# A change to a kernel

A Trainium2 kernel in Tile for eight cores. Each change is traced through the code before it is run; then its result is given, and at the end why.

## The inputs

From the reference program:

~~~python
D_MODEL = 1024
BATCH = 1
SEQ = 256
DEPTH = 2
N_BRANCH = 4
BRANCH_WIDTH = 256
SGU_HEADS = 4
SGU_HEAD_DIM = BRANCH_WIDTH // SGU_HEADS
SGU_CHUNK = 128
CONV_WIDTH = 3
POOL_WINDOWS = (2, 4, 8, 16)
POOL_GROUPS = len(POOL_WINDOWS)
POOL_GROUP_DIM = BRANCH_WIDTH // POOL_GROUPS
GLA_HEADS = 4
GLA_DK = 32
GLA_DV = BRANCH_WIDTH // GLA_HEADS
GLA_RANK = 16
GLA_TAU = 16.0
GLA_CHUNK = 64
D_FF = 2816
N_EXPERTS = 8
TOP_K = 2
EPS = 1e-6
A_COLS = 2 * BRANCH_WIDTH
B_COLS = 3 * BRANCH_WIDTH
C_COLS = BRANCH_WIDTH
D_COLS = 2 * GLA_HEADS * GLA_DK + 2 * GLA_HEADS * GLA_DV + GLA_RANK
G_COLS = N_BRANCH * D_MODEL
IN_COLS = A_COLS + B_COLS + C_COLS + D_COLS + G_COLS
SPLITS = (A_COLS, A_COLS + B_COLS, A_COLS + B_COLS + C_COLS, A_COLS + B_COLS + C_COLS + D_COLS)
N_DENSE = (DEPTH + 1) // 2
N_MOE = DEPTH // 2
kernel_name = "hybrid_gated_multimixer_moe_trunk"
~~~

The reference program's inputs, by name, type and shape, before any split over the cores:

~~~text
x: bfloat16 [1, 256, 1024]
norm_mix: bfloat16 [2, 1024]
w_in: bfloat16 [2, 1024, 6416]
b_gate: bfloat16 [2, 4, 1024]
sgu_w: bfloat16 [2, 4, 128, 128]
sgu_b: bfloat16 [2, 4, 128]
sgu_norm: bfloat16 [2, 256]
conv_w: bfloat16 [2, 3, 256]
conv_b: bfloat16 [2, 256]
pool_w: bfloat16 [2, 4, 64, 64]
pool_scale: bfloat16 [2, 256]
gla_wg2: bfloat16 [2, 16, 128]
gla_bg: bfloat16 [2, 128]
gla_norm: bfloat16 [2, 64]
branch_proj: bfloat16 [2, 4, 256, 1024]
w_out: bfloat16 [2, 1024, 1024]
norm_ffn: bfloat16 [2, 1024]
ffn_w1: bfloat16 [1, 1024, 2816]
ffn_w3: bfloat16 [1, 1024, 2816]
ffn_w2: bfloat16 [1, 2816, 1024]
moe_router: bfloat16 [1, 1024, 8]
moe_w1: bfloat16 [1, 8, 1024, 2816]
moe_w3: bfloat16 [1, 8, 1024, 2816]
moe_w2: bfloat16 [1, 8, 2816, 1024]
final_norm: bfloat16 [1024]
~~~

## The kernel

This version passes the check below. Parts that the changes do not touch are left out, as marked.

~~~python
import ml_dtypes
import numpy as np
import concourse.bass as bass
from concourse import mybir
BF = mybir.dt.bfloat16
HF = mybir.dt.float16
F32 = mybir.dt.float32
ACT = mybir.ActivationFunctionType
OP = mybir.AluOpType
AX = mybir.AxisListType
GROUPS = [list(range(8))]
EPS = 1e-6
SH = ("core_a", "core_b", "hbm")
S, D, F = 256, 1024, 2816
FL = F // 8
CAP = 128
A0, B0, C0, D0, G0 = 0, 512, 1280, 1536, 2320
ET = mybir.EngineType
def input_shard_spec():
    return {
        "norm_ffn": (None, SH),
        "final_norm": (SH,),
        "b_gate": (None, None, SH),
        "conv_w": (None, None, SH),
        "conv_b": (None, SH),
        "pool_scale": (None, SH),
        "sgu_norm": (None, SH),
        "branch_proj": (None, None, None, SH),
        "w_out": (None, None, SH),
        "ffn_w1": (None, None, SH),
        "ffn_w3": (None, None, SH),
        "ffn_w2": (None, SH, None),
        "moe_w1": (None, SH, None, None),
        "moe_w3": (None, SH, None, None),
        "moe_w2": (None, SH, None, None),
    }
def _tables():
    p = np.arange(128)[:, None]
    f = np.arange(128)[None, :]
    ident = (p == f).astype(np.float32)
    ones = np.ones((128, 128), np.float32)
    upper = (p <= f).astype(np.float32)
    iota = np.broadcast_to(np.arange(256)[None, :], (128, 256))
    const = np.concatenate([ident, ones, upper, iota], axis=1)
    band = np.zeros((8, 128, 2, 256), np.float32)
    for r in range(8):
        w = 2 << (r // 2)
        m = np.zeros((256, 256), np.float64)
        for a in range(256):
            n = min(a + 1, w)
            m[a - n + 1 : a + 1, a] = 1.0 / n
            m[a, a] -= 1.0
        band[r] = m.reshape(2, 128, 256).transpose(1, 0, 2)
    return const.astype(np.float16), band.astype(np.float16)
def kernel(tc, ins, outs):
    nc = tc.nc
    with tc.manual_schedule(engines={ET.SP, ET.PE, ET.Activation, ET.DVE, ET.Pool}):
        _kernel(tc, nc, ins, outs[0])
def _kernel(tc, nc, ins, out):
    const_np, band_np = _tables()
    const_d = nc.inline_tensor(const_np, name="const_tab")
    band_d = nc.inline_tensor(band_np, name="band_tab")
    sp, act, pe, dve, pool_e = nc.sync, nc.scalar, nc.tensor, nc.vector, nc.gpsimd
    def dep(a, b, sync=False):
        cls = mybir.DependencyClass.Sync if sync else mybir.DependencyClass.NoSync
        tc.add_manual_dep(a.ins, b.ins.name, mybir.DependencyInfo(cls, mybir.DependencyReason.DATA), reason="order")
    pid_s = sp.partition_id()
    pid_g = pool_e.partition_id()
    def flip(q):
        return q + 1 - (q % 2) * 2
    import contextlib
    with contextlib.ExitStack() as st:
        cpool = st.enter_context(tc.sbuf_pool(name="cpool", bufs=1))
        wpool = st.enter_context(tc.sbuf_pool(name="wpool", bufs=1))
        apool = st.enter_context(tc.sbuf_pool(name="apool", bufs=1))
        tpool = st.enter_context(tc.sbuf_pool(name="tpool", bufs=1))
        tf = st.enter_context(tc.sbuf_pool(name="tf", bufs=12))
        tb = st.enter_context(tc.sbuf_pool(name="tb", bufs=7))
        psum = st.enter_context(tc.psum_pool(name="psum", bufs=8))
        def ps(name, dtype=F32):
            return psum.tile([128, 512 if dtype == F32 else 1024], dtype, name=name, tag="ps")
        def tft(name):
            return tf.tile([128, S], F32, name=name, tag="tf")
        stream = []
        def wdma(out_, in_, window=3):
            d = sp.dma_start(out=out_, in_=in_)
            if window and len(stream) >= window:
                dep(d, stream[-window], sync=True)
            stream.append(d)
            return d
        def load_branch_w(l, window):
            w = ins["w_in"][l].rearrange("(k p) n -> p k n", p=128)
            wb = wpool.tile([128, 8, 448], BF, name=f"wb{l}", tag="wb")
            pool_e.memset(wb[:, :, 144:160], 0.0)
            def ld(a, z, src, n=None):
                wdma(wb[:, :, a:z], w[:, :, src if n is None else bass.ds(src, n)], window)
            h, own, oth = pid_s // 2, pid_s * 32, flip(pid_s) * 32
            ld(128, 144, slice(D0 + 768, D0 + 784))
# ... lines 99 to 111 left out
        def make_rep(l):
            rep = wpool.tile([128, 2, 8, 4, 32], BF, name=f"rep{l}", tag="rep")
            for j in range(2):
                src = wb[l][:, :, 192 + 32 * j : 224 + 32 * j].unsqueeze(2).broadcast_to([128, 8, 4, 32])
                (pool_e if l == 0 and j else dve).tensor_copy(rep[:, j], src)
            return rep
        def load_gate_w(l, window):
            w = ins["w_in"][l].rearrange("(k p) n -> p k n", p=128)
            wg = wpool.tile([128, 4, 8, 128], BF, name=f"wg{l}", tag="wg")
            for i in range(4):
                for j in range(2):
                    load_small(1)
                    wdma(
                        wg[:, i, 4 * j : 4 * j + 4], w[:, 4 * j : 4 * j + 4, bass.ds(pid_s * 128 + (G0 + i * D), 128)], window
                    )
            return wg
        def load_proj_w(l, window):
            wp = wpool.tile([128, 8, 128], BF, name=f"wp{l}", tag="wp")
            for i in range(4):
                wdma(wp[32 * i : 32 * i + 32], ins["branch_proj"][l, i].rearrange("(r c) n -> c r n", c=32), window)
            return wp
        def load_out_w(l, window):
            wo = wpool.tile([128, 8, 128], BF, name=f"wo{l}", tag="wo")
            v_ = ins["w_out"][l].rearrange("(k p) n -> p k n", p=128)
            for j in range(2):
                wdma(wo[:, 4 * j : 4 * j + 4], v_[:, 4 * j : 4 * j + 4], window)
            return wo
        x_tok = apool.tile([128, 2, D], BF, name="x_tok", tag="big1")
        const = cpool.tile([128, const_np.shape[1]], HF, name="const")
        sp.dma_start(out=const[:], in_=const_d[:, :])
        for n in range(2):
            sp.dma_start(out=x_tok[:, n], in_=ins["x"][0, n * 128 : n * 128 + 128])
        ident = const[:, 0:128]
        ones = const[:, 128:256]
        upper = const[:, 256:384]
        onup = const[:, 128:384].rearrange("p (a t) -> p a t", a=2)
        iota = const[:, 384:640]
        mh = cpool.tile([128, 2], F32, name="mh")
        dve.memset(mh[:], -0.5)
        warm = cpool.tile([128, 1], F32, name="warm")
        dve.memset(warm[:], 0.0)
        zer = cpool.tile([128, S], F32, name="zer")
        dve.memset(zer[:], 0.0)
        rown = cpool.tile([8, 128], BF, name="rown")
        act.dma_start(out=rown[:], in_=ins["norm_mix"][0].rearrange("(k p) -> k p", p=128))
        rowa = cpool.tile([10, 128], BF, name="rowa")
        rowb = cpool.tile([12, 128], BF, name="rowb")
        rowc = cpool.tile([5, 128], BF, name="rowc")
        wb, wg, wp, wo = [None, None], [None, None], [None, None], [None, None]
        wg2 = cpool.tile([16, 2, 32], BF, name="wg2")
        band = cpool.tile([128, 2, 256], HF, name="band")
        sgw = cpool.tile([128, 2, 128], BF, name="sgw")
        sgb = cpool.tile([1, 2, 128], BF, name="sgb")
        sgn = cpool.tile([128, 2, 32], BF, name="sgn")
        pw = cpool.tile([64, 2, 32], BF, name="pw")
        rt = cpool.tile([128, 8], BF, name="rt")
        oh8 = cpool.tile([128, 8], HF, name="oh8")
        x_own = apool.tile([128, 2, 128], BF, name="x_own")
        wg2r = cpool.tile([16, 2, 4, 32], BF, name="wg2r")
        cx = cpool.tile([128, S + 2], HF, name="cx")
        cs = cpool.tile([128, 2], F32, name="cs")
        halfc = cpool.tile([128, 2, 32], BF, name="halfc")
        ident32 = cpool.tile([128, 128], F32, name="ident32")
        ones32 = cpool.tile([128, 128], F32, name="ones32")
        gq = pool_e
        h2 = pid_g // 2
        with nc.allow_non_contiguous_dma(reason="small parameter loads"):
            gq.dma_start(out=wg2[:], in_=ins["gla_wg2"][:, :, bass.ds(h2 * 32, 32)].rearrange("l r c -> r l c"))
            for l in range(2):
# ... lines 181 to 190 left out
        wb[0] = load_branch_w(0, None)
        pool_e.tensor_copy(ident32[:], ident)
        pool_e.tensor_copy(wg2r[:], wg2[:].unsqueeze(2).broadcast_to([16, 2, 4, 32]))
        with nc.allow_non_contiguous_dma(reason="small parameter loads"):
            gq.dma_start(out=rowb[2:8, 32:64], in_=ins["conv_w"].rearrange("l i c -> (l i) c"))
            gq.dma_start(out=rowb[0:2, 32:64], in_=ins["conv_b"][:, :])
# ... lines 197 to 217 left out
        def load_small(n):
            with nc.allow_non_contiguous_dma(reason="small parameter loads"):
                for _ in range(min(n, len(small))):
                    o_, i_ = small.pop(0)
                    sp.dma_start(out=o_, in_=i_)
        sp.dma_start(out=x_own[:], in_=ins["x"][0][:, bass.ds(pid_s * 128, 128)].rearrange("(n p) d -> p n d", p=128))
        wg[0] = load_gate_w(0, 4)
        load_small(100)
        wp[0] = load_proj_w(0, 4)
        zdum = zer[:].bitcast(HF)
        def keep_warm(n):
            p = ps("pdum")
            for _ in range(n):
                pe.matmul(p[:, 0:512], zdum[:, 0:128], zdum[:, 0:512], start=True, stop=True)
        act.activation(warm[:], warm[:], ACT.Softplus)
        keep_warm(8)
        identb = cpool.tile([128, 128], BF, name="identb")
        dve.tensor_copy(identb[:], ident)
        pta = ps("pta", BF)
        pe.transpose(pta[:, 0:8], rown[:], identb[0:8, 0:8])
        g0f = cpool.tile([128, 8], F32, name="g0f")
        dve.tensor_copy(g0f[:], pta[:, 0:8])
        ss0 = cpool.tile([128, 2], F32, name="ss0")
        junk = apool.tile([128, D], BF, name="junk", tag="junk")
        act.activation(junk[:], x_tok[:, 0], ACT.Square, accum_out=ss0[:, 0:1])
        act.activation(junk[:], x_tok[:, 1], ACT.Square, accum_out=ss0[:, 1:2])
        hT = apool.tile([128, 8, S], HF, name="hT0", tag="xa")
        pts = [ps(f"pt{kk}", BF) for kk in range(2)]
# ... lines 246 to 249 left out
        for k in range(8):
            a = (k % 4) * 256
            if k >= 6:
                act.activation(hT[:, k], pts[k // 4][:, a : a + 256], ACT.Copy, scale=g0f[:, k : k + 1])
            else:
                dve.tensor_scalar(hT[:, k], pts[k // 4][:, a : a + 256], g0f[:, k : k + 1], None, OP.mult)
        def make_r(name, ss):
            r = tpool.tile([128, 6], F32, name=f"r_{name}", tag="r4")
            dve.tensor_scalar(r[:, 0:2], ss, 1.0 / D, EPS, OP.mult, OP.add)
            dve.tensor_scalar(r[:, 4:6], ss, EPS / D, EPS * EPS, OP.mult, OP.add)
            pool_e.tensor_tensor(r[:, 0:2], r[:, 0:2], mh[:], OP.pow)
            dg = tft(f"dg_{name}")
            for n in range(2):
                dve.tensor_scalar(dg[:, n * 128 : n * 128 + 128], ident32[:], r[:, n : n + 1], None, OP.mult)
            dve.tensor_tensor(r[:, 2:4], r[:, 0:2], r[:, 0:2], OP.mult)
            return r, dg
        def make_rb(name, dg):
            p = ps(f"prb_{name}")
            pe.matmul(p[:, 0:S], ones32[:], dg[:], start=True, stop=True)
            rb = tpool.tile([128, S], F32, name=f"rb_{name}", tag="rb")
            act.copy(rb[:], p[:, 0:S])
            return rb
        def allgather(name, src, f, tag=None, dtype=HF):
            ev = apool.tile([128, 8, f], dtype, name=name, tag=tag or name)
            with tc.collective(replica_groups=GROUPS, shared_outs=[ev[:]], sems=1) as cc:
                inc = cc.remote_dma_broadcast_einops(ev[:], src, remote_sem=cc.sems[0], repeat="R p f -> S p R f")
                cc.wait_inc(cc.sems[0], inc, acquire=[ev[:]])
            return ev
        def alltoall(name, part):
            ev = apool.tile([128, 8, S], HF, name=name, tag="ya")
            with tc.collective(replica_groups=GROUPS, shared_outs=[ev[:]], sems=1) as cc:
                inc = cc.remote_dma_broadcast_einops(
                    ev[:].rearrange("p r f -> p (r f)"),
                    part[:].rearrange("p r f -> p (r f)"),
                    remote_sem=cc.sems[0],
                    rearrange="R p (S f) -> S p (R f)",
                )
                cc.wait_inc(cc.sems[0], inc, acquire=[ev[:]])
            return ev
        spin = cpool.tile([128, 1], F32, name="spin")
        def norm_exchange(name, gcol, route=False):
            xg = tb.tile([128, S], HF, name=f"xg_{name}", tag="tb")
            dve.tensor_scalar(xg[:], xres[:], pf[:, gcol : gcol + 1], None, OP.mult)
            sq = tb.tile([128, S], BF, name=f"sq_{name}", tag="tb")
            act.activation(sq[:], xres[:], ACT.Square)
            w_ = 9 if route else 1
            p1 = ps(f"pss_{name}")
            p1v = p1[:, 0 : 2 * w_].rearrange("p (n e) -> p n e", n=2)
            if route:
                ptt = ps("pxt", HF)
                for n in range(2):
                    pe.matmul(p1v[:, n, 1:9], xg[:, n * 128 : n * 128 + 128], rt[:], start=True, stop=True)
                for n in range(2):
                    pe.transpose(ptt[:, n * 128 : n * 128 + 128], xg[:, n * 128 : n * 128 + 128], ident)
                xg = tpool.tile([128, 2, 128], HF, name="xtk")
                dve.tensor_copy(xg[:], ptt[:, 0:256].rearrange("p (n f) -> p n f", n=2))
            for n in range(2):
                pe.matmul(p1v[:, n, 0:1], sq[:, n * 128 : n * 128 + 128], ones[:, 0:1], start=True, stop=True)
            if not route:
                keep_warm(8)
            ss1 = tpool.tile([128, 2, w_], F32, name=f"ss1_{name}", tag="ss1")
            dve.tensor_copy(ss1[:], p1v)
            ssa = apool.tile([128, 8, 2, w_], F32, name=f"ssa_{name}", tag="ssa")
            if route:
                xa = apool.tile([128, 2, 8, 128], HF, name="xta", tag="big1")
            else:
                xa = apool.tile([128, 8, S], HF, name=f"xa_{name}", tag="xa")
            with tc.collective(replica_groups=GROUPS, shared_outs=[xa[:], ssa[:]], sems=2) as cc:
                def send_x():
                    pat = "R p n f -> S p n R f" if route else "R p f -> S p R f"
                    return cc.remote_dma_broadcast_einops(xa[:], xg[:], remote_sem=cc.sems[0], repeat=pat)
                def send_s():
                    return cc.remote_dma_broadcast_einops(ssa[:], ss1[:], remote_sem=cc.sems[1], repeat="R p n f -> S p R n f")
                if route:
# ... lines 324 to 327 left out
                    cc.wait_inc(cc.sems[0], i0, acquire=[xa[:]])
                else:
                    i0 = send_x()
                    i1 = send_s()
# ... lines 332 to 334 left out
            ss = tpool.tile([128, 2, w_], F32, name=f"ss_{name}", tag="ss")
            dve.tensor_reduce(ss[:], ssa[:].rearrange("p r n e -> p n e r"), AX.X, OP.add)
            if route:
                return xa, ss
            r, dg = make_r(name, ss[:, :, 0])
            return xa, r, dg
        scT = cpool.tile([128, 2, S], HF, name="scT")
# ... lines 342 to 344 left out
        def prep_bias():
            ptb = ps("ptb", BF)
            pe.transpose(ptb[:, 0:10], rowa[:], identb[0:10, 0:10])
            hbs = cpool.tile([128, 10], F32, name="hbs")
            dve.tensor_scalar(hbs[:, 0:2], ptb[:, 0:2], -1.0, None, OP.mult)
            dve.tensor_scalar(hbs[:, 2:10], ptb[:, 2:10], 0.5, None, OP.mult)
            return hbs
        pf = cpool.tile([128, 17], F32, name="pf")
        def prep_branch():
# ... lines 354 to 358 left out
            cd = cpool.tile([128, 6, 32], BF, name="cdiag")
# ... lines 360 to 365 left out
            t = cpool.tile([128, 2, 128], BF, name="sgwT")
            dve.tensor_tensor(
                t[:],
                ptb[:, 128:384].rearrange("p (l c) -> p l c", l=2),
                upper.unsqueeze(1).broadcast_to([128, 2, 128]),
                OP.mult,
            )
# ... lines 373 to 375 left out
        def prep_gains():
            ptb = ps("ptd", BF)
            pe.transpose(ptb[:, 0:5], rowc[:], identb[0:5, 0:5])
            dve.tensor_copy(pf[:, 12:17], ptb[:, 0:5])
        hbs = xres = None
        def mixer(l, hT, r, dg):
# ... lines 382 to 384 left out
            def tgroup(name, lhs, m):
                p = ps(name)
                for k in range(8):
                    pe.matmul(p[0:m, 0:S], lhs(k), hT[:, k], start=(k == 0), stop=(k == 7))
                return p
            def rep(j):
                return lambda k: b_rep[:, j, k].rearrange("p a c -> p (a c)")
            y = apool.tile([128, S], HF, name=f"y{l}", tag="y")
            sg = apool.tile([128, 4, S], HF, name=f"sg{l}", tag="sg")
# ... lines 394 to 398 left out
            glr = tpool.tile([16, S], HF, name=f"glr{l}", tag="glr")
# ... lines 400 to 402 left out
            pg = ps(f"pg{l}")
            pe.matmul(pg[:, 0:S], wg2r[:, l].rearrange("p a c -> p (a c)"), glr[:], start=True, stop=True)
            spl = tft(f"spl{l}")
            act.activation(spl[:], pg[:, 0:S], ACT.Softplus, scale=-1.0, bias=hbs[:, l : l + 1])
# ... lines 407 to 409 left out
            for n in range(2):
                for k in range(8):
                    pe.matmul(
                        pvv[:, n], hT[:, k, n * 128 : n * 128 + 128], b[:, k, 256:448], start=(k == 0), stop=(k == 7)
                    )
            pq = tgroup(f"pq{l}", rep(1), 128)
            cum = tft(f"cum{l}")
            dve.tensor_tensor_scan(cum[:], spl[:], zer[:], 0.0, OP.add, OP.add)
            for n in range(1, 4):
                dve.tensor_scalar(cs[32 * n : 32 * n + 32, 0:1], cum[32 * n : 32 * n + 32, 64 * n - 1 : 64 * n], -1.0 / 16, None, OP.mult)
            dve.tensor_scalar(cs[:, 1:2], cs[:, 0:1], -1.0, None, OP.mult)
            vz = tpool.tile([128, 2, 128], HF, name=f"vz{l}", tag="vz")
# ... lines 422 to 428 left out
            vq = tpool.tile([128, 2, 64], F32, name=f"vq{l}", tag="vq")
# ... lines 430 to 432 left out
            if l == 0:
                pool_e.tensor_tensor(sgn[:], sgn[:], halfc[:], OP.mult)
            dve.scalar_tensor_tensor(vq[:], vq[:], C_GG, v, OP.add, OP.mult)
            act.activation(vq[:], vq[:], ACT.Tanh, scale=C_G2 / 2)
            qdec = tft(f"qdec{l}")
            dve.scalar_tensor_tensor(qdec[:], pq[:, 0:S], 32.0**-0.5, e2[:], OP.mult, OP.mult)
            p1 = tgroup(f"p1_{l}", lambda k: b[:, k, 0:128], 128)
            gv = tpool.tile([128, 2, 64], HF, name=f"gv{l}", tag="gv")
            for n in range(2):
                act.activation(gv[:, n], pvv[:, n, 128:192], ACT.Copy, scale=r[:, 2 + n : 3 + n])
            v2 = tpool.tile([128, 2, 64], F32, name=f"v2{l}", tag="v2")
            dve.scalar_tensor_tensor(v2[:], vq[:], 1.0, v, OP.add, OP.mult)
            if l == 0:
                prep_branch()
            p1s = tft(f"p1s{l}")
            dve.tensor_tensor(p1s[:], p1[:, 0:S], rb[:], OP.mult)
            nv = tpool.tile([128, 2], F32, name=f"nv{l}", tag="nv")
            nrm = tpool.tile([128, 2], F32, name=f"nrm{l}", tag="nrm")
            jk = tpool.tile([128, 64], F32, name=f"jk{l}", tag="jk")
# ... lines 452 to 455 left out
            def gate_mm(i):
                return tgroup(f"pgate{l}_{i}", lambda k: g[:, i, k], 128)
            def gate_ev(i, p):
                gs = tft(f"gs{l}_{i}")
                dve.tensor_tensor(gs[:], p[:, 0:S], rb[:], OP.mult)
                c = 2 + 4 * l + i
                act.activation(sg[:, i], gs[:], ACT.Tanh, scale=0.5, bias=hbs[:, c : c + 1])
            pcs = []
            for n in range(4):
                pc = ps(f"pc{l}_{n}")
                pcs.append(pc)
                for s_ in range(n // 2 + 1):
                    m_ = 64 if n % 2 == 0 and s_ == n // 2 else 128
                    pe.matmul(
                        pc[0:m_, s_ * 64 : s_ * 64 + 64],
                        khat[32 * n : 32 * n + 32, s_ * 128 : s_ * 128 + m_],
                        qdec[32 * n : 32 * n + 32, 64 * n : 64 * n + 64],
                        start=True,
                        stop=True,
                        tile_position=(32 * n, 0),
                    )
            dve.tensor_tensor(scT[0:64, 0, 0:64], pcs[0][0:64, 0:64], upper[0:64, 0:64], OP.mult)
            dve.tensor_tensor(scT[:, 0, 64:128], pcs[1][:, 0:64], upper[:, 64:128], OP.mult)
            act.copy(scT[:, 0, 128:192], pcs[2][:, 0:64])
            dve.tensor_tensor(
                scT[:, :, 192:256], pcs[3][:, 0:128].rearrange("p (a t) -> p a t", a=2), onup[:, :, 64:128], OP.mult
            )
            dve.tensor_tensor(scT[0:64, 1, 128:192], pcs[2][0:64, 64:128], upper[0:64, 0:64], OP.mult)
            dve.tensor_tensor(cx[32:64, 2 : S + 2], p1s[32:64], p4s[32:64], OP.mult)
            dve.tensor_scalar(nv[:], nv[:], 1.0 / 256, EPS, OP.mult, OP.add)
            pool_e.tensor_tensor(nv[:], nv[:], mh[:], OP.pow)
            th = tft(f"th{l}")
            act.activation(th[:], p1s[:], ACT.Tanh, scale=0.5)
            pg0 = gate_mm(0)
            po = ps(f"po{l}")
            pe.matmul(po[:, 0:64], scT[:, 0, 0:128], gv[:, 0], start=True, stop=True)
            pe.matmul(po[:, 64:128], scT[:, 0, 128:256], gv[:, 0], start=True, stop=False)
            pe.matmul(po[:, 64:128], scT[:, 1, 128:256], gv[:, 1], start=False, stop=True)
            for n in range(2):
                act.activation(jk[:], po[:, n * 64 : n * 64 + 64], ACT.Square, accum_out=nrm[:, n : n + 1])
            dve.scalar_tensor_tensor(uq[0:32], uq[0:32], C_GG, p1s[0:32], OP.add, OP.mult)
            dve.scalar_tensor_tensor(nrm[:], nrm[:], 1.0 / 64, r[:, 4:6], OP.mult, OP.add)
            pool_e.tensor_tensor(nrm[:], nrm[:], mh[:], OP.pow)
            act.activation(th[0:32], uq[0:32], ACT.Tanh, scale=C_G2 / 2)
# ... lines 500 to 507 left out
            pl = tpool.tile([64, S], HF, name=f"pl{l}", tag="pl")
            act.copy(pl[:], pp[0:64, 0:S])
            vn = tpool.tile([128, 2, 32], HF, name=f"vn{l}", tag="vn")
            for n in range(2):
                dve.scalar_tensor_tensor(vn[:, n], v2[:, n, 0:32], nv[:, n : n + 1], sgn[:, l], OP.mult, OP.mult)
            dve.scalar_tensor_tensor(y[32:64], pcv[32:64, 0:S], pf[32:64, l : l + 1], p1s[64:96], OP.add, OP.mult)
            pm = ps(f"pm{l}")
            for n in range(2):
                pe.matmul(pm[0:32, n * 128 : n * 128 + 128], vn[:, n], sgwT[l], start=True, stop=False)
                pe.matmul(pm[0:32, n * 128 : n * 128 + 128], ones[0:1, 0:32], sgb[:, l], start=False, stop=True)
            ur = tft(f"ur{l}")
            dve.scalar_tensor_tensor(ur[:], th[:], 1.0, p1s[:], OP.add, OP.mult)
            on = tpool.tile([128, 2, 32], HF, name=f"on{l}", tag="on")
            for n in range(2):
                dve.tensor_scalar(on[:, n], po[:, n * 64 : n * 64 + 32], nrm[:, n : n + 1], None, OP.mult)
            pp2 = ps(f"pp2{l}")
            pe.matmul(pp2[64:96, 0:S], pw[:, l], pl[:], start=True, stop=True, tile_position=(0, 64))
            act.activation(y[64:96], pp2[64:96, 0:S], ACT.Copy, scale=pf[64:96, 8 + l : 9 + l])
            po2 = ps(f"po2{l}")
            for n in range(2):
                pe.matmul(po2[96:128, n * 128 : n * 128 + 128], on[:, n], ident, start=True, stop=True, tile_position=(0, 96))
            dve.tensor_scalar(ur[96:128], ur[96:128], pf[96:128, 10 + l : 11 + l], 0.5, OP.mult, OP.mult)
            dve.scalar_tensor_tensor(y[0:32], pm[0:32, 0:S], UFAC, ur[0:32], OP.mult, OP.mult)
# ... lines 531 to 534 left out
            for i in range(2, 4):
                dve.tensor_scalar(sg[:, i], sg[:, i], 1.0, None, OP.add)
            if l == 0:
                xres = apool.tile([128, S], F32, name="xres")
                pt = ps("ptx", BF)
                for n in range(2):
                    pe.transpose(pt[:, n * 128 : n * 128 + 128], x_own[:, n], identb[:])
                act.copy(xres[:], pt[:, 0:256])
                prep_gains()
            keep_warm(2)
# ... lines 545 to 556 left out
            mm = [tb.tile([128, S], HF, name=f"m{l}_{i}", tag="tb") for i in range(4)]
            for i in range(2, 4):
                act.copy(mm[i][:], pj[i][:, 0:S])
            for i in range(2):
                dve.scalar_tensor_tensor(mm[i][:], sg[:, i], 1.0, pj[i][:, 0:S], OP.add, OP.mult)
            for i in range(2, 4):
                dve.tensor_tensor(mm[i][:], mm[i][:], sg[:, i], OP.mult)
            dve.tensor_tensor(mm[0][:], mm[0][:], mm[1][:], OP.add)
            dve.tensor_tensor(mm[2][:], mm[2][:], mm[3][:], OP.add)
            mg = tb.tile([128, S], HF, name=f"mg{l}", tag="tb")
            dve.tensor_tensor(mg[:], mm[0][:], mm[2][:], OP.add)
            keep_warm(8)
            ma = allgather(f"ma{l}", mg[:], S, tag="ma")
            pw_ = ps(f"pwo{l}")
            for rr in range(8):
                pe.matmul(pw_[:, 0:S], wo[l][:, rr], ma[:, rr], start=(rr == 0), stop=(rr == 7))
            dve.scalar_tensor_tensor(xres[:], pw_[:, 0:S], 0.5, xres[:], OP.mult, OP.add)
        UFAC = 0.5
        w1 = wpool.tile([128, 8, FL], BF, name="w1", tag="fw1")
        w3 = wpool.tile([128, 8, FL], BF, name="w3", tag="fw3")
# ... lines 577 to 583 left out
        w2r = wpool.tile([128, 3, D], BF, name="w2r", tag="fw2")
# ... lines 585 to 587 left out
        def fload(n):
            for _ in range(min(n, len(fq))):
                wdma(*fq.pop(0))
        mw1 = wpool.tile([128, 8, F], BF, name="mw1")
        mw3 = wpool.tile([128, 8, F], BF, name="mw3")
# ... lines 593 to 596 left out
        for hf in range(2):
            for j in range(8):
                a, z = hf * 1408, hf * 1408 + 1408
                mlist.append((mw1[:, j, a:z], m1v[:, j, a:z]))
                mlist.append((mw3[:, j, a:z], m3v[:, j, a:z]))
        def mload(n):
            for _ in range(min(n, len(mlist))):
                wdma(*mlist.pop(0))
        reps = [make_rep(0), None]
# ... lines 606 to 613 left out
        def ffn_mm(i, j, m):
            w = (w1, w3)[j]
            p = ps(f"pf{i}{j}")
            for k in range(8):
                pe.matmul(p[0:m, 0:S], w[:, k, i * 128 : i * 128 + m], xa[:, k], start=(k == 0), stop=(k == 7))
            return p
        def ffn_act(i, m, pa, pb_):
            ar = tft(f"ar{i}")
            dve.tensor_tensor(ar[0:m], pa[0:m, 0:S], rb[0:m], OP.mult)
            th = tft(f"fth{i}")
            act.activation(th[0:m], ar[0:m], ACT.Tanh, scale=0.5)
            br = tft(f"br{i}")
            dve.scalar_tensor_tensor(br[0:m], pb_[0:m, 0:S], 0.5, rb[0:m], OP.mult, OP.mult)
            dve.scalar_tensor_tensor(ar[0:m], th[0:m], 1.0, ar[0:m], OP.add, OP.mult)
            av = tb.tile([128, S], HF, name=f"av{i}", tag="tb")
            dve.tensor_tensor(av[0:m], ar[0:m], br[0:m], OP.mult)
            return av
        def ffn_out(i, m, av):
            for d in range(8):
                pe.matmul(
                    pfs[d // 2][:, (d % 2) * 256 : (d % 2) * 256 + 256],
                    w2r[0:m, i, d * 128 : d * 128 + 128],
                    av[0:m],
                    start=(i == 0 and d % 2 == 0),
                    stop=(i == 2 and d % 2 == 1),
                )
# ... lines 640 to 652 left out
        fpart = apool.tile([128, 8, S], HF, name="fpart", tag="big2")
        for q in range(4):
            o_ = fpart[:, 2 * q : 2 * q + 2]
            i_ = pfs[q][:, 0:512].rearrange("p (a t) -> p a t", a=2)
            if q % 2 == 0:
                act.copy(o_, i_)
            else:
                dve.tensor_copy(o_, i_)
        wg[1] = load_gate_w(1, 3)
        wp[1] = load_proj_w(1, 3)
        wo[1] = load_out_w(1, 3)
        fin = alltoall("fin", fpart)
        act.activation(warm[:], warm[:], ACT.Softplus)
        keep_warm(8)
        po = ps("pffn")
        for rr in range(8):
            pe.matmul(po[:, 0:S], ident, fin[:, rr], start=(rr == 0), stop=(rr == 7))
        dve.tensor_tensor(xres[:], xres[:], po[:, 0:S], OP.add)
        xa, r, dg = norm_exchange("m1", 13)
        mload(100)
        mixer(1, xa, r, dg)
        xta, lgs = norm_exchange("f1", 15, route=True)
        mw2 = []
        for i, t in enumerate(("mw2_0", "mw2_1", "fw1", "fw3", "fw2", "wb", "rep", "wg")):
            a, z = (i * 3, min(22, i * 3 + 3)) if t != "rep" else (18, 20)
            if t == "wg":
                a, z = 20, 22
            t = wpool.tile([128, z - a, D], BF, name=f"mw2_{i}", tag=t)
            for q in range(z - a):
                wdma(t[:, q], m2v[:, a + q])
                mw2.append(t[:, q])
        rs = tpool.tile([128, 2], F32, name="rs")
        dve.tensor_scalar(rs[:], lgs[:, :, 0], 1.0 / D, EPS, OP.mult, OP.add)
        pool_e.tensor_tensor(rs[:], rs[:], mh[:], OP.pow)
        lg = lgs[:, :, 1:9]
        lgm = tpool.tile([128, 2, 8], F32, name="lgm")
        dve.tensor_tensor(lgm[:], lg, oh8[:].unsqueeze(1).broadcast_to([128, 2, 8]), OP.mult)
        own = tpool.tile([128, 2], F32, name="own")
        dve.tensor_reduce(own[:], lgm[:], AX.X, OP.add)
        top = tpool.tile([128, 2, 8], F32, name="top")
        wk = tpool.tile([128, 2, 8], F32, name="wk")
        cmb = tpool.tile([128, 2], F32, name="cmb")
        msk = tpool.tile([128, 2], F32, name="msk")
        mskb = tpool.tile([128, 2], HF, name="mskb")
        for n in range(2):
            dve.max(top[:, n], lg[:, n, 0:8])
        dve.tensor_tensor(msk[:], own[:], top[:, :, 1], OP.is_ge)
        dve.tensor_copy(mskb[:], msk[:])
        dve.tensor_tensor(wk[:, :, 0], own[:], top[:, :, 0], OP.subtract)
        dve.tensor_tensor(wk[:, :, 1], top[:, :, 1], top[:, :, 0], OP.subtract)
        for n in range(2):
            dve.tensor_scalar(wk[:, n, 0:2], wk[:, n, 0:2], rs[:, n : n + 1], None, OP.mult)
        act.activation(wk[:, :, 2:4], wk[:, :, 0:2], ACT.Exp)
        dve.tensor_scalar(wk[:, :, 4], wk[:, :, 3], 1.0, None, OP.add)
        dve.reciprocal(wk[:, :, 4], wk[:, :, 4])
        dve.tensor_tensor(cmb[:], wk[:, :, 2], wk[:, :, 4], OP.mult)
        dve.tensor_tensor(cmb[:], cmb[:], msk[:], OP.mult)
        pos_p = ps("ppos")
        pe.matmul(pos_p[:, 0:1], upper, mskb[:, 0:1], start=True, stop=True)
        pe.matmul(pos_p[:, 1:2], ones, mskb[:, 0:1], start=True, stop=False)
        pe.matmul(pos_p[:, 1:2], upper, mskb[:, 1:2], start=False, stop=True)
        pos = tpool.tile([128, 2], F32, name="pos")
        dve.tensor_scalar(pos[:], pos_p[:, 0:2], -1.0, None, OP.add)
        sr = tpool.tile([128, 2, CAP], HF, name="sr")
        sc = tpool.tile([128, 2, CAP], HF, name="sc")
        rm = tpool.tile([128, 2], F32, name="rm")
        dve.tensor_tensor(rm[:], rs[:, 0:2], msk[:], OP.mult)
        for n in range(2):
            dve.tensor_scalar(sr[:, n], iota[:, 0:CAP], pos[:, n : n + 1], rm[:, n : n + 1], OP.is_equal, OP.mult)
            dve.tensor_scalar(sc[:, n], iota[:, 0:CAP], pos[:, n : n + 1], cmb[:, n : n + 1], OP.is_equal, OP.mult)
        he = apool.tile([128, 8, CAP], HF, name="he", tag="junk")
        xtf = xta[:].rearrange("p n r f -> p n (r f)")
        for k4 in range(2):
            pge = ps(f"pge{k4}")
            for a in range(4):
                k = k4 * 4 + a
                for n in range(2):
                    pe.matmul(
                        pge[:, a * 128 : a * 128 + 128],
                        xtf[:, n, k * 128 : k * 128 + 128],
                        sr[:, n],
                        start=(n == 0),
                        stop=(n == 1),
                    )
            o_ = he[:, k4 * 4 : k4 * 4 + 4]
            i_ = pge[:, 0:512].rearrange("p (a c) -> p a c", a=4)
            if k4 == 0:
                dve.tensor_copy(o_, i_)
            else:
                act.copy(o_, i_)
        pct = ps("pct", HF)
        for n in range(2):
            pe.transpose(pct[0:CAP, n * 128 : n * 128 + 128], sc[:, n], ident)
        cT = tpool.tile([CAP, S], HF, name="cT")
        dve.tensor_scalar(cT[:], pct[0:CAP, 0:S], 0.5, None, OP.mult)
        ae0 = apool.tile([128, 16, CAP], HF, name="ae0", tag="hT")
        ae1 = apool.tile([128, 6, CAP], HF, name="ae1")
        ae = [ae0[:, i] if i < 16 else ae1[:, i - 16] for i in range(22)]
        for i in range(22):
            pa = ps(f"pea{i}")
            for k in range(8):
                pe.matmul(pa[:, 0:CAP], mw1[:, k, i * 128 : i * 128 + 128], he[:, k], start=(k == 0), stop=(k == 7))
            pb_ = ps(f"peb{i}")
            for k in range(8):
                pe.matmul(pb_[:, 0:CAP], mw3[:, k, i * 128 : i * 128 + 128], he[:, k], start=(k == 0), stop=(k == 7))
            sl = tpool.tile([128, CAP], F32, name=f"esl{i}", tag=f"esl{i % 2}")
            act.activation(sl[:], pa[:, 0:CAP], ACT.Tanh, scale=0.5)
            dve.scalar_tensor_tensor(sl[:], sl[:], 1.0, pa[:, 0:CAP], OP.add, OP.mult)
            dve.tensor_tensor(ae[i], sl[:], pb_[:, 0:CAP], OP.mult)
        ye = apool.tile([CAP, D], HF, name="ye", tag="sg")
        py = [ps("py0"), ps("py1")]
        for i, j in [(i, j) for i in range(14) for j in range(2)] + [(i, j) for j in range(2) for i in range(14, 22)]:
            pe.matmul(py[j][0:CAP, 0:512], ae[i], mw2[i][:, j * 512 : j * 512 + 512], start=(i == 0), stop=(i == 21))
        dve.tensor_copy(ye[:, 0:512], py[0][0:CAP, 0:512])
        act.copy(ye[:, 512:1024], py[1][0:CAP, 0:512])
        part = apool.tile([128, 8, S], HF, name="part", tag="big2")
        for m2 in range(4):
            pq = ps(f"psc{m2}")
            for a in range(2):
                m = m2 * 2 + a
                pe.matmul(pq[:, a * 256 : a * 256 + 256], ye[:, m * 128 : m * 128 + 128], cT[:], start=True, stop=True)
            o_ = part[:, m2 * 2 : m2 * 2 + 2]
            i_ = pq[:, 0:512].rearrange("p (a t) -> p a t", a=2)
            if m2 % 2 == 0:
                dve.tensor_copy(o_, i_)
            else:
                act.copy(o_, i_)
        pr_all = alltoall("pr_all", part)
        keep_warm(8)
        pf_ = ps("pfin")
        for r in range(8):
            pe.matmul(pf_[:, 0:S], ident, pr_all[:, r], start=(r == 0), stop=(r == 7))
        dve.tensor_tensor(xres[:], xres[:], pf_[:, 0:S], OP.add)
        xg = tb.tile([128, S], HF, name="xgf", tag="tb")
        dve.tensor_scalar(xg[:], xres[:], pf[:, 16:17], None, OP.mult)
        sq = tb.tile([128, S], BF, name="sqf", tag="tb")
        act.activation(sq[:], xres[:], ACT.Square)
        ptx = ps("ptf", HF)
        for n in range(2):
            pe.transpose(ptx[:, n * 128 : n * 128 + 128], xg[:, n * 128 : n * 128 + 128], ident)
        pss = ps("pssf")
        for n in range(2):
            pe.matmul(pss[:, n : n + 1], sq[:, n * 128 : n * 128 + 128], ones[:, 0:1], start=True, stop=True)
        pay = tpool.tile([128, 130], F32, name="pay")
        dve.tensor_copy(pay[:, 0:128].bitcast(HF), ptx[:, 0:256])
        act.copy(pay[:, 128:130], pss[:, 0:2])
        pa_all = allgather("pa_all", pay[:], 130, tag="ma", dtype=F32)
        ssf = tpool.tile([128, 2], F32, name="ssf")
        dve.tensor_reduce(ssf[:], pa_all[:, :, 128:130].rearrange("p r n -> p n r"), AX.X, OP.add)
        rf = tpool.tile([128, 2], F32, name="rf")
        dve.tensor_scalar(rf[:], ssf[:], 1.0 / D, EPS, OP.mult, OP.add)
        pool_e.tensor_tensor(rf[:], rf[:], mh[:], OP.pow)
        ot = apool.tile([128, 2, 8, 128], BF, name="ot", tag="big1")
        dve.tensor_scalar(ot[:, 0], pa_all[:, :, 0:64].bitcast(HF), rf[:, 0:1], None, OP.mult)
        act.activation(ot[:, 1, 0:4], pa_all[:, 0:4, 64:128].bitcast(HF), ACT.Copy, scale=rf[:, 1:2])
        dve.tensor_scalar(ot[:, 1, 4:8], pa_all[:, 4:8, 64:128].bitcast(HF), rf[:, 1:2], None, OP.mult)
        for n in range(2):
            (sp if n == 0 else act).dma_start(
                out=out[0, n * 128 : n * 128 + 128, :], in_=ot[:, n].rearrange("p r f -> p (r f)")
            )
~~~

## The check

Each version is built for the chip and then run in the instruction-level simulator with its race detector on. The run must end, and the outputs must be finite and agree with the reference within bounds. A version can fail by a data race, a semaphore race, a deadlock, NaN or inf, wrong values, a read of memory that it has not written, or a refusal by the build. The simulator fills memory that was never written with NaN and refuses most reads of bytes that still belong to an earlier tile. Tile gives a tile its slot at its first write; tiles of one tag take their slots in the order in which the code first writes them, while other ready work may be reordered; a deadlock over slots is found when the kernel is built.

## Change 1, to the kernel above

~~~diff
--- before.py
+++ after.py
@@ -16,6 +16,7 @@
 CAP = 128
 A0, B0, C0, D0, G0 = 0, 512, 1280, 1536, 2320
 ET = mybir.EngineType
+I32 = mybir.dt.int32
 def input_shard_spec():
     return {
         "norm_ffn": (None, SH),
@@ -698,6 +699,52 @@
             dve.max(top[:, n], lg[:, n, 0:8])
         dve.tensor_tensor(msk[:], own[:], top[:, :, 1], OP.is_ge)
         dve.tensor_copy(mskb[:], msk[:])
+        for i in range(5):
+            pe.matmul(ps(f"pzero{i}")[:, 0:512], zdum[:, 0:128], zdum[:, 0:512], start=True, stop=True)
+        pos_p = ps("ppos")
+        pe.matmul(pos_p[:, 2:3], ones, mskb[:, 0:1], start=True, stop=False)
+        pe.matmul(pos_p[:, 2:3], ones, mskb[:, 1:2], start=False, stop=True)
+        pe.matmul(pos_p[:, 0:1], upper, mskb[:, 0:1], start=True, stop=True)
+        pe.matmul(pos_p[:, 1:2], ones, mskb[:, 0:1], start=True, stop=False)
+        pe.matmul(pos_p[:, 1:2], upper, mskb[:, 1:2], start=False, stop=True)
+        pos = tpool.tile([128, 2], F32, name="pos")
+        dve.tensor_scalar(pos[:], pos_p[:, 0:2], -1.0, None, OP.add)
+        cnt = tpool.tile([128, 2], I32, name="cnt")
+        dve.tensor_scalar(cnt[:, 0:1], pos_p[:, 2:3], 1.0, float(CAP), OP.max, OP.min)
+        dve.tensor_copy(cnt[:, 1:2], pos_p[:, 2:3])
+        sr = tpool.tile([128, 2, CAP], HF, name="sr")
+        sc = tpool.tile([128, 2, CAP], HF, name="sc")
+        rm = tpool.tile([128, 2], F32, name="rm")
+        dve.tensor_tensor(rm[:], rs[:, 0:2], msk[:], OP.mult)
+        def one_hot(out_, p_, w_):
+            for n in range(2):
+                dve.tensor_scalar(out_[:, n], iota[:, 0:CAP], p_[:, n : n + 1], w_[:, n : n + 1], OP.is_equal, OP.mult)
+        one_hot(sr, pos, rm)
+        ncol = pe.value_load(cnt[0:1, 0:1], min_val=1, max_val=CAP)
+        shape = pe.shape_register(0)
+        pe.move_shape([shape], [[(1, ncol)]])
+        he = apool.tile([128, 8, CAP], BF, name="he", tag="junk")
+        xtf = xta[:].rearrange("p n r f -> p n (r f)")
+        def gather(sel):
+            for k4 in range(4):
+                pge = ps("pge")
+                for a in range(2):
+                    k = k4 * 2 + a
+                    for n in range(2):
+                        pe.matmul(
+                            pge[:, a * CAP : a * CAP + CAP],
+                            xtf[:, n, k * 128 : k * 128 + 128],
+                            sel[:, n],
+                            start=(n == 0),
+                            stop=(n == 1),
+                        )
+                o_ = he[:, k4 * 2 : k4 * 2 + 2]
+                i_ = pge[:, 0 : 2 * CAP].rearrange("p (a c) -> p a c", a=2)
+                if k4 % 2 == 0:
+                    dve.tensor_copy(o_, i_)
+                else:
+                    act.copy(o_, i_)
+        gather(sr)
         dve.tensor_tensor(wk[:, :, 0], own[:], top[:, :, 0], OP.subtract)
         dve.tensor_tensor(wk[:, :, 1], top[:, :, 1], top[:, :, 0], OP.subtract)
         for n in range(2):
@@ -707,76 +754,71 @@
         dve.reciprocal(wk[:, :, 4], wk[:, :, 4])
         dve.tensor_tensor(cmb[:], wk[:, :, 2], wk[:, :, 4], OP.mult)
         dve.tensor_tensor(cmb[:], cmb[:], msk[:], OP.mult)
-        pos_p = ps("ppos")
-        pe.matmul(pos_p[:, 0:1], upper, mskb[:, 0:1], start=True, stop=True)
-        pe.matmul(pos_p[:, 1:2], ones, mskb[:, 0:1], start=True, stop=False)
-        pe.matmul(pos_p[:, 1:2], upper, mskb[:, 1:2], start=False, stop=True)
-        pos = tpool.tile([128, 2], F32, name="pos")
-        dve.tensor_scalar(pos[:], pos_p[:, 0:2], -1.0, None, OP.add)
-        sr = tpool.tile([128, 2, CAP], HF, name="sr")
-        sc = tpool.tile([128, 2, CAP], HF, name="sc")
-        rm = tpool.tile([128, 2], F32, name="rm")
-        dve.tensor_tensor(rm[:], rs[:, 0:2], msk[:], OP.mult)
-        for n in range(2):
-            dve.tensor_scalar(sr[:, n], iota[:, 0:CAP], pos[:, n : n + 1], rm[:, n : n + 1], OP.is_equal, OP.mult)
-            dve.tensor_scalar(sc[:, n], iota[:, 0:CAP], pos[:, n : n + 1], cmb[:, n : n + 1], OP.is_equal, OP.mult)
-        he = apool.tile([128, 8, CAP], HF, name="he", tag="junk")
-        xtf = xta[:].rearrange("p n r f -> p n (r f)")
-        for k4 in range(2):
-            pge = ps(f"pge{k4}")
-            for a in range(4):
-                k = k4 * 4 + a
-                for n in range(2):
-                    pe.matmul(
-                        pge[:, a * 128 : a * 128 + 128],
-                        xtf[:, n, k * 128 : k * 128 + 128],
-                        sr[:, n],
-                        start=(n == 0),
-                        stop=(n == 1),
-                    )
-            o_ = he[:, k4 * 4 : k4 * 4 + 4]
-            i_ = pge[:, 0:512].rearrange("p (a c) -> p a c", a=4)
-            if k4 == 0:
-                dve.tensor_copy(o_, i_)
-            else:
-                act.copy(o_, i_)
-        pct = ps("pct", HF)
-        for n in range(2):
-            pe.transpose(pct[0:CAP, n * 128 : n * 128 + 128], sc[:, n], ident)
+        one_hot(sc, pos, cmb)
         cT = tpool.tile([CAP, S], HF, name="cT")
-        dve.tensor_scalar(cT[:], pct[0:CAP, 0:S], 0.5, None, OP.mult)
+        def combine_matrix():
+            pct = ps("pct", HF)
+            for n in range(2):
+                pe.transpose(pct[0:CAP, n * 128 : n * 128 + 128], sc[:, n], ident)
+            dve.tensor_scalar(cT[:], pct[0:CAP, 0:S], 0.5, None, OP.mult)
         ae0 = apool.tile([128, 16, CAP], HF, name="ae0", tag="hT")
         ae1 = apool.tile([128, 6, CAP], HF, name="ae1")
         ae = [ae0[:, i] if i < 16 else ae1[:, i - 16] for i in range(22)]
-        for i in range(22):
+        ye = apool.tile([CAP, D], HF, name="ye", tag="sg")
+        part = apool.tile([128, 8, S], HF, name="part", tag="big2")
+        def hidden(i, counted):
+            def mm(p, w):
+                for k in range(8):
+                    o_, i_ = p[:, 0:CAP], he[:, k]
+                    if counted:
+                        o_, i_ = o_.shape_from_register(shape), i_.shape_from_register(shape)
+                    pe.matmul(o_, w[:, k, i * 128 : i * 128 + 128], i_, start=(k == 0), stop=(k == 7))
             pa = ps(f"pea{i}")
-            for k in range(8):
-                pe.matmul(pa[:, 0:CAP], mw1[:, k, i * 128 : i * 128 + 128], he[:, k], start=(k == 0), stop=(k == 7))
+            mm(pa, mw1)
             pb_ = ps(f"peb{i}")
-            for k in range(8):
-                pe.matmul(pb_[:, 0:CAP], mw3[:, k, i * 128 : i * 128 + 128], he[:, k], start=(k == 0), stop=(k == 7))
+            mm(pb_, mw3)
             sl = tpool.tile([128, CAP], F32, name=f"esl{i}", tag=f"esl{i % 2}")
             act.activation(sl[:], pa[:, 0:CAP], ACT.Tanh, scale=0.5)
             dve.scalar_tensor_tensor(sl[:], sl[:], 1.0, pa[:, 0:CAP], OP.add, OP.mult)
             dve.tensor_tensor(ae[i], sl[:], pb_[:, 0:CAP], OP.mult)
-        ye = apool.tile([CAP, D], HF, name="ye", tag="sg")
-        py = [ps("py0"), ps("py1")]
-        for i, j in [(i, j) for i in range(14) for j in range(2)] + [(i, j) for j in range(2) for i in range(14, 22)]:
-            pe.matmul(py[j][0:CAP, 0:512], ae[i], mw2[i][:, j * 512 : j * 512 + 512], start=(i == 0), stop=(i == 21))
-        dve.tensor_copy(ye[:, 0:512], py[0][0:CAP, 0:512])
-        act.copy(ye[:, 512:1024], py[1][0:CAP, 0:512])
-        part = apool.tile([128, 8, S], HF, name="part", tag="big2")
-        for m2 in range(4):
-            pq = ps(f"psc{m2}")
-            for a in range(2):
-                m = m2 * 2 + a
-                pe.matmul(pq[:, a * 256 : a * 256 + 256], ye[:, m * 128 : m * 128 + 128], cT[:], start=True, stop=True)
-            o_ = part[:, m2 * 2 : m2 * 2 + 2]
-            i_ = pq[:, 0:512].rearrange("p (a t) -> p a t", a=2)
-            if m2 % 2 == 0:
-                dve.tensor_copy(o_, i_)
-            else:
-                act.copy(o_, i_)
+        def down():
+            py = [ps("py0"), ps("py1")]
+            for i, j in [(i, j) for i in range(14) for j in range(2)] + [(i, j) for j in range(2) for i in range(14, 22)]:
+                pe.matmul(py[j][0:CAP, 0:512], ae[i], mw2[i][:, j * 512 : j * 512 + 512], start=(i == 0), stop=(i == 21))
+            dve.tensor_copy(ye[:, 0:512], py[0][0:CAP, 0:512])
+            act.copy(ye[:, 512:1024], py[1][0:CAP, 0:512])
+        def scatter(more):
+            for m2 in range(4):
+                pq = ps(f"psc{m2}")
+                for a in range(2):
+                    m = m2 * 2 + a
+                    pe.matmul(pq[:, a * 256 : a * 256 + 256], ye[:, m * 128 : m * 128 + 128], cT[:], start=True, stop=True)
+                o_ = part[:, m2 * 2 : m2 * 2 + 2]
+                i_ = pq[:, 0:512].rearrange("p (a t) -> p a t", a=2)
+                if more:
+                    dve.tensor_tensor(o_, i_, o_, OP.add)
+                elif m2 % 2 == 0:
+                    dve.tensor_copy(o_, i_)
+                else:
+                    act.copy(o_, i_)
+        for i in range(22):
+            hidden(i, i > 2)
+            if i == 8:
+                combine_matrix()
+        down()
+        scatter(False)
+        total = nc.values_load(cnt[0:1, 1:2], min_val=0, max_val=S)
+        for q in range(1, -(-S // CAP)):
+            with tc.If(total > q * CAP):
+                dve.tensor_scalar(pos[:], pos[:], -float(CAP), None, OP.add)
+                one_hot(sr, pos, rm)
+                one_hot(sc, pos, cmb)
+                combine_matrix()
+                gather(sr)
+                for i in range(22):
+                    hidden(i, False)
+                down()
+                scatter(True)
         pr_all = alltoall("pr_all", part)
         keep_warm(8)
         pf_ = ps("pfin")
~~~

### Trace

1. Hunks in order.
 - Hunk 1 adds `I32`.
 - Hunk 2 adds five `pzero{i}` tiles, each 512 fp32 columns of one bank under tag `ps`.
 - It moves `ppos` up and adds column 2, the total. It adds `cnt` int32 [128,2].
 - It moves `sr`, `sc` and `rm` into `one_hot` form. A PE register `ncol` and a shape register are loaded from `cnt`.
 - `he` changes from HF to BF. `gather` now uses four `pge` tiles of 256 columns instead of two of 512.
 - Hunk 3 puts `pct` in `combine_matrix`, called after i == 8. `hidden` takes `counted`, and its matmuls for i > 2 run over `ncol` columns.
 - `down` and `scatter` become functions. A `tc.If(total > 128)` block repeats the expert for overflow rows.

2. Are the new accumulation groups in `ppos` safe in one bank? Column 2 opens with start=True and closes with start=False. Column 0 is then a single matmul, and column 1 opens and closes. The Trainium skill's PSUM page says first_mm clears bits over the whole bank but not data. No group is open when another starts, so columns 2, 0 and 1 keep their sums. Columns 0..2 are all written before `pos_p[:, 0:2]` and `pos_p[:, 2:3]` are read. This closes.

3. Are `cnt` and its loads written and legal? `cnt[:, 0:1]` holds max(total,1) capped at 128, and `cnt[:, 1:2]` the total. VectorE reads PSUM and writes int32 to SBUF. `ones` gives every partition the same total, so partition 0 is valid. Both loads follow the writes to `cnt`, which is a tracked tile. Counts are small integers, exact in fp32.

4. Is `gather` sound? `pge` is used with k4 = 0..3 and a = 0,1. Column spans are 0:128 and 128:256, and k runs 0,1 then 2,3 through 6,7. Each span opens at n=0 and closes at n=1 before the next opens. The evacuation reads columns 0:256, all written. `he[:, 0:2]` through `he[:, 6:8]` cover all eight. The operands are HF x HF; then `he` BF meets `mw1` BF. Rounding to bf16 is coarser than fp16, but the weights are bf16 already and other paths use bf16.

5. Are `sr` and `sc` ready? `one_hot(sr, pos, rm)` follows `rm` and `pos`. `one_hot(sc, pos, cmb)` comes after the last product into `cmb`. `combine_matrix` writes `cT` at i == 8, before `scatter` reads it. `pct` columns 0:256 HF are written by two transposes and read in full.

6. What does `hidden` write and read? For i = 0, 1, 2 `counted` is False: eight matmuls write `pa[:, 0:128]`, likewise `pb_`. For i = 3 the output is `o_.shape_from_register(shape)` with `[[(1, ncol)]]`, so only `ncol` columns from column 0 are written, in both tiles. The same holds for i = 12 and i = 21. The readers are unchanged:
 `act.activation(sl[:], pa[:, 0:CAP], ACT.Tanh, scale=0.5)`
 `dve.scalar_tensor_tensor(sl[:], sl[:], 1.0, pa[:, 0:CAP], OP.add, OP.mult)`
 `dve.tensor_tensor(ae[i], sl[:], pb_[:, 0:CAP], OP.mult)`
 Each reads all 128 columns.

7. Can `ncol` be 128 everywhere? 256 tokens with top-2 give about 512 selections over 8 experts, a mean of 64. All eight cores cannot reach 128. With 64 on a core, columns 64..127 of `pea3` and `peb3` are read but never written under those tiles. At least one core has a gap for any ordinary routing.

8. What lies in those columns? Taking the eight slots in rotation from a: `pzero` fills a..a+4, `ppos` a+5, `pge` a+6, a+7, a, a+1, `pea0` to `peb2` a+2..a+7. `pea3` then takes a and `peb3` a+1, where columns 64..127 hold `pge` numbers of the third and fourth gather tile. So the bytes are finite, not the NaN fill. `pea4` takes a+2, with leftovers of `pea0`.

9. Would the leftovers hurt the values? `ae[i]` columns past `ncol` carry finite junk, so `ye` rows past `ncol` are junk. `cT` rows there are zero, since no `pos` equals those iota values for a selected token, and an unselected token has weight 0. Zero times finite is zero. `pct` leaves fp16 pairs with values at most 0.5 or 1 in magnitude, which as fp32 are finite. Arithmetic alone therefore gives right results.

10. Does the simulator allow the read? The check says it refuses most reads of bytes that still belong to an earlier tile. Columns 64..127 of `pea3` were last written as `pge`; `pea3` takes the slot at its first write, and that write covers only `ncol` columns. No line writes the rest under `pea3`. The five `pzero` matmuls do not help: they write under their own names, and later tiles take the slots. The full passes for i = 0..2 likewise write as `pea0`..`peb2`. The suspicion is followed to a refused read, first at the Tanh of i = 3. The remaining doubt is whether the register-shaped output is recorded with its full static extent.

11. The `If` block: `total` is at most 128 if the passing version already fitted CAP, so it is skipped. If taken, `pos` shifts by 128, `sr`, `sc`, `cT` and `he` are rewritten, and `scatter(True)` adds into `part`. PSUM pressure inside it is at most two open tiles in `hidden` and two in `down`, of eight. `part` is written fully by `scatter(False)` first. No hang is visible.

12. Space: `sl`, `cT`, `ye` and `part` keep shape; `he` stays two bytes per element; `cnt` adds 8 bytes a partition, padded to 32.

13. Weighing: routing, order, groups and values hold. The riskiest access is the 128-column read of `pa` and `pb_` after an `ncol`-column write. Finite leftovers protect the numbers but not the ownership of the bytes. The forecast is a refused read of another tile's data at i = 3, with a pass possible if the dynamic shape counts as the full write.

Verdict before the run: it reads memory that it has not written, or goes out of bounds (chance of passing: 36 in 100).

### Result

The version read memory that it had not written, or went out of bounds.

~~~text
concourse.bass_interp.WorkerFailure: Worker process crashed during simulation: 1 (exit code 1), 2 (exit code 1), 3 (exit code 1), 4 (exit code 1), 5 (exit code 1), 6 (exit code 1), 7 (exit code 1), 8 (exit code 1)
Worker 1 raised RuntimeError: Attempt to read data for psum tensor pea3_1410 (id: 100) accessed memory that's potentially conflicting with
- pge_1316 (line 82, id: 92)
(The other workers' errors are in this exception's `raised`, and on stderr.)
~~~

## Trying a fix

Step 10 found this fault: `pea3_1410` (id 100) reads columns that its counted matmuls left to the third `pge`, `pge_1316` (id 92), eight slots earlier. The register's width did not count as 128. Each counted tile, `peb{i}` included, needs one full-width opening write.

~~~diff
--- before.py
+++ after.py
@@ -771,5 +771,5 @@
                 for k in range(8):
                     o_, i_ = p[:, 0:CAP], he[:, k]
-                    if counted:
+                    if counted and k > 0:
                         o_, i_ = o_.shape_from_register(shape), i_.shape_from_register(shape)
                     pe.matmul(o_, w[:, k, i * 128 : i * 128 + 128], i_, start=(k == 0), stop=(k == 7))
~~~

The k = 0 matmul now writes all 128 columns of every `pea{i}` and `peb{i}`; k = 1..7 add over `ncol`. The tail holds zeros, since `he` columns past the count are zero. Its columns never see a stop, but `ffn_out` already leaves even halves so. The risk left is a later fault that the refusal hid, in register-shaped access or the `If` block; a pass is likelier. Chance of passing: 80 in 100.

The patched version passed the check.

The pass confirms that a full-width k = 0 write in each counted group satisfies the ownership rule, and that the accumulation over `ncol` columns gives right values; the patched version was not run on a chip. The patch removes the refused read. It writes zeros where the leftovers add nothing to the result either, so it satisfies the check and likely leaves a chip's numbers as they were. It gives up the counted width in one of eight matmuls of each group, 38 in all. The five `pzero` matmuls remain and protect nothing. The result does not show whether any core entered the `If` block.

## Why change 1 failed

The deciding rule is the stated check: most reads of bytes that still belong to an earlier tile are refused, even when they are finite. Before the change every group wrote `pa[:, 0:CAP]` or `pb_[:, 0:CAP]` at full width, so each new tile owned all that its readers took.

For a chip, likely only the checker objects (not run). The unused `sr` columns are zero, so the leftover `pge` columns are zeros, and the matching `cT` rows are zero too.

The trace in hindsight. The forecast was right. Step 6 set the `ncol`-column write beside the 128-column reads, step 8 gave the slot, and step 10 drew the refusal.

Step 9 has a false part: "`ae[i]` columns past `ncol` carry finite junk, so `ye` rows past `ncol` are junk". `sr` is zero in those columns, so the `pge` and `he` columns there are zero. In step 8's rotation the `pct` words later reach only `peb` tiles, whose `sl` factor is zero, so those `ae` columns and `ye` rows come out zero. In the patched version the k = 0 matmul writes those zeros itself.

The doubt in steps 10 and 13, that a register-shaped write might count at full extent, is settled: it does not.

To carry over. When a register-shaped write replaces a fixed-width one into a rotating PSUM tile, compare the columns written under that tile's own name with those its readers take; earlier fills under other names do not count for this checker.
